# A change to a kernel

A Trainium2 kernel in Tile. Each change is traced through the code before it is run; then its result is given, and at the end why.

## The inputs

From the reference program:

~~~python
D_MODEL = 1024
BATCH = 1
SEQ = 512
DEPTH = 1
N_META = 16
CHUNK = 128
PAD = CHUNK - N_META
RET_HEADS = 4
RET_DK = D_MODEL // RET_HEADS
RET_DV = 2 * RET_DK
SB_HEADS = D_MODEL // 64
SB_DH = 64
D_FF = -(-8 * D_MODEL // (3 * 256)) * 256
ROPE_BASE = 10000.0
NORM_EPS = 1e-6
GN_EPS = 1e-5
PROJ_SPLIT = (
    RET_HEADS * RET_DK,
    RET_HEADS * RET_DK,
    RET_HEADS * RET_DV,
    RET_HEADS * RET_DV,
    SB_HEADS * SB_DH,
    SB_HEADS * SB_DH,
    SB_HEADS * SB_DH,
    D_MODEL,
    D_MODEL,
)
PROJ_WIDTH = sum(PROJ_SPLIT)
HEAD_DIM = 64
MIX_WIDTH = D_MODEL
W_A = MIX_WIDTH // 2
W_B = MIX_WIDTH - W_A
N_HEADS_A = W_A // HEAD_DIM
N_HEADS_B = W_B // HEAD_DIM
CONV_A_WIDTH = 3
CONV_B_WIDTH = 31
IN_PROJ_WIDTH = 3 * W_A + 2 * W_B
D_FF_2 = ((8 * D_MODEL // 3 + 255) // 256) * 256
RMS_EPS = 1e-6
LN_EPS = 1e-5
_drawn_inputs = setup_inputs
def setup_inputs(seed=0):
    out = dict(first_inputs(seed))
    for name, value in second_inputs(seed + 1).items():
        if name != "x":
            out[name + "_2"] = value
    return out
def setup_inputs(seed=0):
    import zlib
    import numpy as np
    out = dict(_drawn_inputs(seed))
    spreads = {}
    factors = {'norm_mix_post': 2.669,
     'norm_ffn_pre': 2.716,
     'norm_ffn_post': 12.965,
     'conv_b_bias_2': 43.416,
     'ln_b_gain_2': 155.24,
     'ln_b_bias_2': 200.0,
     'pre_mix_norm_2': 4.566,
     'post_mix_norm_2': 15.38,
     'pre_ffn_norm_2': 3.675,
     'post_ffn_norm_2': 17.784,
     'meta_tokens_2': 2.678}
    for name, (base, spread) in spreads.items():
        noise = np.random.default_rng([zlib.crc32(name.encode()), seed]).standard_normal(out[name].shape)
        drawn = base * np.exp(spread * noise) if base else spread * noise
        out[name] = __import__('jax').numpy.asarray(drawn.astype(out[name].dtype))
    for name, factor in factors.items():
        out[name] = (out[name] * factor).astype(out[name].dtype)
    return out
~~~

## The kernel

This version passes the check below. Parts that the changes do not touch are left out, as marked.

~~~python
from contextlib import ExitStack
import numpy as np
import concourse.bass as bass
import concourse.tile as tile
from concourse import mybir
from concourse.masks import make_identity
F32 = mybir.dt.float32
F32R = mybir.dt.float32r
BF16 = mybir.dt.bfloat16
AF = mybir.ActivationFunctionType
ALU = mybir.AluOpType
PSUM = bass.MemoryType.PSUM
# ... lines 13 to 16 left out
H_R = 4
# ... lines 18 to 26 left out
def _blk(name, r0, nk, c0, ncol):
    return ("B", name, r0, nk, c0, ncol)
def _feat(name, c0):
    return _blk(name, 0, 8, c0, 128)
def make_plan():
    p = []
    for kk in range(2):
        p.append(_blk("w_in", 512 * kk, 4, SV, 256))
# ... lines 35 to 44 left out
    for h in range(H_R):
# ... lines 46 to 48 left out
        if h > 0:
            for mm in range(4):
                p.append(("R", "w_ret_out", 512 * (h - 1), mm))
        for base in (RV, RG):
            for b in range(2):
                for kk in range(2):
                    p.append(_blk("w_in", 512 * kk, 4, base + 512 * h + 256 * b, 256))
    for mm in range(4):
        p += [_feat("w_in", GA + 256 * mm), _feat("w_in", GA + 256 * mm + 128)]
        p.append(("R", "w_ret_out", 512 * (H_R - 1), mm))
    for k in range(8):
        p.append(_blk("w_out", 128 * k, 1, 0, 1024))
# ... lines 61 to 63 left out
    for hf in range(2):
        for kk in range(11):
            p.append(_blk("w_ffn_out", 256 * kk, 2, 512 * hf, 512))
# ... lines 67 to 73 left out
    for k in range(8):
        p.append(_blk("w_out_2", 128 * k, 1, 0, 1024))
# ... lines 76 to 78 left out
    for hf in range(2):
        for kk in range(11):
            p.append(_blk("w_down_2", 256 * kk, 2, 512 * hf, 512))
    return p
def pack_weights(inputs, plan):
    out = np.empty((len(plan), 128, 1024), np.float32)
    for i, s in enumerate(plan):
# ... lines 86 to 94 left out
def shape_constants():
    half = D // H_R // 2
# ... lines 97 to 99 left out
    log_g = np.log1p(-(2.0 ** (-5.0 - np.arange(H_R))))[:, None, None]
    s = np.arange(128)[None, :, None]
    t = np.arange(T)[None, None, :]
    scale = (D // H_R) ** -0.5
# ... lines 104 to 111 left out
        self.after, self.ring = after, ring
class Order:
    def __init__(self):
        self.now, self.n, self.tasks = 0.0, 0, []
        self.clock, self.ready, self.used = {}, {}, {}
        self.banks = {}
        self.waiting, self.readers, self.maker = [], {}, {}
    def op(self, engine, cost, outs, ins):
        t = max([self.clock.get(engine, 0.0)] + [
            self.ready.get(x.tensor.name, 0.0) + (210.0 if self.maker.get(x.tensor.name) == engine == "vec" else 130.0)
            for x in ins] + [u + 130.0 for x in ins for e, u in self.banks.get(x.tensor.name, {}).items() if e != engine]) + cost
# ... lines 123 to 127 left out
        for x in outs:
            self.maker[x.tensor.name] = engine
            self.ready[x.tensor.name] = t + (2200.0 if engine == "dma" else 0.0)
    def left(self, *tiles):
        return max(0.0, max(self.ready.get(x.tensor.name, 0.0) for x in tiles) + 100.0 - self.now)
# ... lines 133 to 171 left out
    def at(self, e):
        return max([e.after] + [self.ready.get(x.tensor.name, 0.0) + 130.0 for x in e.ins])
# ... lines 174 to 183 left out
    def dispatch(self):
# ... lines 185 to 189 left out
        for engine in ("act", "vec"):
            while True:
                free = max(self.clock.get(engine, 0.0), self.now)
# ... lines 193 to 207 left out
class Engine:
    def __init__(self, engine, order, name):
        self.engine, self.order, self.name = engine, order, name
    def cost(self, op, out, ins, kw):
# ... lines 212 to 216 left out
        if self.name == "act":
            extra = sum(100.0 for k in ("accum_out", "scale", "bias") if hasattr(kw.get(k), "tensor"))
# ... lines 219 to 236 left out
class Ring:
    def __init__(self, pool, order, bufs):
        self.pool, self.order, self.bufs, self.live = pool, order, bufs, []
    def tile(self, shape, dt, **kw):
        if len(self.live) == self.bufs:
            old = self.live.pop(0)
            self.order.force(self.order.readers.pop(old, []))
            self.order.now = max(self.order.now, self.order.used.get(old, 0.0) + 100.0)
# ... lines 245 to 247 left out
    def free(self):
        od, live = self.order, self.live
        return len(live) < self.bufs or (all(e.done for e in od.readers.get(live[0], []))
                                         and od.used.get(live[0], 0.0) + 100.0 <= od.now)
class Stream:
    def __init__(self, sync, act, vec, order, raw, pool_hi, pool_lo, src, plan, n_raws):
        self.sync, self.act, self.vec, self.order, self.raw, self.pools, self.src, self.plan = sync, act, vec, order, raw, (pool_hi, pool_lo), src, plan
        self.n_raws = n_raws
        self.n_raw = self.n_split = self.n_got = 0
        self.raws, self.parts, self.place = {}, {}, {}
    def load(self, upto):
        while self.n_raw < min(upto, len(self.plan)):
            t = self.raw.tile([128, 1024], F32, tag="wr", name="wr")
# ... lines 261 to 263 left out
    def split(self, upto, wait=True):
        while self.n_split < min(upto, len(self.plan)):
# ... lines 266 to 268 left out
            pools = self.place.get(n, self.pools)
            hi = pools[0].tile([128, 1024], F32R, tag="wh", name="wh")
            lo = pools[1].tile([128, 1024], F32R, tag="wl", name="wl")
            slack = 5000.0 * (n - self.n_got + 1) - SLACK
# ... lines 273 to 283 left out
    def ahead(self, n):
        self.split(self.n_got + n, wait=False)
    def get(self, spec, ahead=2):
        assert self.plan[self.n_got] == spec, (self.plan[self.n_got], spec)
        self.split(self.n_got + 1)
        hi, lo, work = self.parts.pop(self.n_got)
        self.order.force(work)
        self.n_got += 1
        self.split(self.n_got + ahead, wait=False)
        return hi, lo
def body(tc, io, plan):
    nc = tc.nc
    with ExitStack() as ctx:
        pers = ctx.enter_context(tc.tile_pool(name="pers", bufs=1))
        rawp = ctx.enter_context(tc.tile_pool(name="rawp", bufs=3))
        whp = ctx.enter_context(tc.tile_pool(name="whp", bufs=4))
        wlp = ctx.enter_context(tc.tile_pool(name="wlp", bufs=4))
        gpool = ctx.enter_context(tc.tile_pool(name="gpool", bufs=2))
        stat = ctx.enter_context(tc.tile_pool(name="stat", bufs=8))
        ctx.enter_context(tc.manual_schedule())
# ... lines 304 to 306 left out
        ws = Stream(sync, act, vec, od, rawp, whp, wlp, io["w"], plan, 3)
# ... lines 308 to 312 left out
        def stall(*xs):
            for x in xs:
                if not x.tensor.name.startswith(PARTWISE):
                    od.now = max(od.now, od.ready.get(x.tensor.name, 0.0) + 100.0)
        def mm(out, a, b, start, stop):
# ... lines 318 to 320 left out
            od.ready[out.tensor.name] = od.now
# ... lines 322 to 325 left out
        def transpose(out, x):
# ... lines 327 to 330 left out
            od.ready[out.tensor.name] = od.now
# ... lines 332 to 340 left out
        def rstd_var(v, P=128):
# ... lines 342 to 344 left out
        def rstd(a, b, P=128):
# ... lines 346 to 353 left out
        def to_hT(hn, P, col0, pspool, tag, extra=None):
# ... lines 355 to 365 left out
        def pre_norm(x, P, g, col0, work, pspool, tag="t", extra=None, bufs=2):
# ... lines 367 to 379 left out
        def when_norm(x, P, g, col0, into, after=0.0):
# ... lines 381 to 410 left out
        def half(src, g, t, into, then):
# ... lines 412 to 415 left out
            def mult():
                vec.tensor_tensor(t, src, g, op=ALU.mult)
                then(s)
            od.when("act", STEP, (src,), square, (src, t), into)
        def finish(c, t, s, dst, then, into):
# ... lines 421 to 425 left out
            def add(i, r):
# ... lines 427 to 429 left out
                if not left[0]:
                    then(c, into)
# ... lines 432 to 438 left out
        def xfeat(spec, P, act=None, act0=NM):
            w = ws.get(spec)
            ps = P.tile([128, 512], F32, tag="mm", name="ps_x")
            featT(w, [(ps, act0, T)], act or hT)
            return ps
        def lfeat(spec, P, then=None):
            w = ws.get(spec)
            out = []
            for i in range(2):
                ps = P.tile([128, 512], F32, tag="mm", name="ps_l")[:, 0:HALF]
                featT(w, [(ps, HALF * i, HALF)], hT)
                if then:
                    then(i, ps)
# ... lines 452 to 462 left out
        def nat_block(base, emit_x, emit_m, P, amid=None, ahead=2):
            w = []
            for kk in range(2):
                c = ws.get(_blk("w_in", 512 * kk, 4, base, 256), ahead)
                w.append([x.rearrange("p (k c) -> p k c", c=256) for x in c])
            for c in range(4):
                ps = P.tile([128, 512], F32, tag="mm", name="ps_n")
# ... lines 470 to 476 left out
                ps = P.tile([128, 512], F32, tag="mm", name="ps_m")
# ... lines 478 to 491 left out
        mwork = mixer1.enter_context(tc.tile_pool(name="mwork", bufs=1))
        mst = mixer1.enter_context(tc.tile_pool(name="mstp", bufs=1)).tile([128, 8, 48], F32R, name="mst")
        front = ExitStack()
        F = front.enter_context(tc.tile_pool(name="F", bufs=1, side="right"))
# ... lines 496 to 499 left out
        ws.load(1)
        sync.dma_start(out=x0[1], in_=io["x"][128:256])
        ws.load(2)
# ... lines 503 to 507 left out
        ws.load(3)
# ... lines 509 to 520 left out
        def open_ysb():
            p = ysb_stack.enter_context(tc.tile_pool(name="ysbp", bufs=1, side="right"))
            ysb.extend([p.tile([128, 8, 512], F32R, name="ysb_hi"), p.tile([128, 8, 512], F32R, name="ysb_lo")])
            sgp.append(ysb_stack.enter_context(tc.tile_pool(name="sgp", bufs=5, side="right")))
# ... lines 525 to 528 left out
        with tc.tile_pool(name="S", bufs=2) as S, tc.tile_pool(name="SC", bufs=1) as SC, \
                tc.tile_pool(name="SZ", bufs=2, space=PSUM) as SZ, tc.tile_pool(name="SP", bufs=1, space=PSUM) as SP, \
                tc.tile_pool(name="SP2", bufs=3, space=PSUM) as SP2:
            PA, PR, PZ, P2 = Ring(SP, od, 1), Ring(SP, od, 2), Ring(SZ, od, 2), Ring(SP2, od, 3)
            def warm_up(n):
                ps = P2.tile([128, 512], F32, tag="mm", name="ps_w")
# ... lines 535 to 543 left out
            def norm_ahead(c):
# ... lines 545 to 547 left out
                if c in (1, 3):
                    ws.ahead((c + 1) // 2)
# ... lines 550 to 555 left out
            ws.split(1)
# ... lines 557 to 559 left out
            ws.split(2)
# ... lines 561 to 576 left out
                be = S.tile([128, L], F32, tag="be", name="be", bufs=4)
# ... lines 578 to 659 left out
            def stick(spacing):
                na, nb, part, started = 0, 0, 0, -1e9
                while st["heads"] < 16:
# ... lines 663 to 666 left out
                    elif nb in bes and od.ready[bes[nb].tensor.name] + 500.0 <= od.now and PR.free() and len(heads) < 2:
# ... lines 668 to 687 left out
                pv = P2.tile([128, 512], F32, tag="mm", name="ps_v")
# ... lines 689 to 694 left out
                pm = P2.tile([128, 512], F32, tag="mm", name="ps_v")
                transpose(pm[0:NM, 0:128], vT[:, 0:NM])
                stack(vm, 64, 32, pm[0:NM, 0:128])
            for p in range(8):
# ... lines 699 to 729 left out
                def ready(p, x, parts):
                    while not all_done(parts):
                        yield 150.0
                    yield od.left(*x[0], *x[1], x[2])
                    qkv[p] = x
                od.spawn(ready(p, (q, k, klo) + vs[p], parts))
                if 1 <= p < 7:
                    vT = S.tile([128, L], F32, tag="vT", name="vT", bufs=1)
                    lfeat(_feat("w_in", SV + 128 * (p + 1)), P2,
                          lambda i, ps: act.activation(vT[:, cs(HALF * i, HALF)], ps, AF.Copy))
                    turning = od.later(od.left(vT), lambda p=p, vT=vT: turn_v(p + 1, vT))
            for m in range(5):
                gate_b(m, P2)
            od.done(stick_task)
        macc = mixer1.enter_context(tc.tile_pool(name="macc", bufs=1))
        msb = macc.tile([128, 8, 512], F32, name="msb")
        with tc.tile_pool(name="BP", bufs=4, space=PSUM) as BP:
            for m in range(8):
                ps = xfeat(_feat("w_sb_out", 128 * m), BP, act=ysb, act0=0)
                vec.tensor_tensor(msb[:, m], sgb.pop(m), ps, op=ALU.mult)
                if m < 3:
                    gate_b(m + 5, BP)
        ysb_stack.close()
        macc2 = mixer1.enter_context(tc.tile_pool(name="macc2", bufs=1))
        ret = macc2.tile([128, 8, 512], F32, name="ret")
        yT = [macc2.tile([128, 4, 512], F32R, name=n) for n in ("yT_hi", "yT_lo")]
        sga = macc2.tile([128, 2, 512], F32, name="sga")
        rp, rs = ExitStack(), ExitStack()
        R2 = rp.enter_context(tc.tile_pool(name="R2", bufs=1, space=PSUM))
        RP = rp.enter_context(tc.tile_pool(name="RP", bufs=4, space=PSUM))
        R = rs.enter_context(tc.tile_pool(name="R", bufs=1))
        rot = R.tile([128, 2, L], F32, name="rot")
        sync.dma_start(out=rot, in_=io["rot"])
        cos, sin = rot[:, 0], rot[:, 1]
        rvm, sM = zeroed(R, [80, 512], 2)
        off = [0, 512, 896, 1152]
        def rotate(ps1, ps2, dst, c0, s0, n):
            ts = []
            for a, b in ((ps1, cos), (ps2, sin), (ps1, sin), (ps2, cos)):
                t = R.tile([128, 512], F32, tag="tA", name="rt", bufs=6)
                vec.tensor_tensor(t[:, 0:n], a, b[:, cs(c0, n)], op=ALU.mult)
                ts.append(t[:, 0:n])
            vec.tensor_tensor(ts[0], ts[0], ts[1], op=ALU.subtract)
            act.activation(dst[0][:, 0, cs(s0, n)], ts[0], AF.Copy)
            vec.tensor_tensor(ts[2], ts[2], ts[3], op=ALU.add)
            act.activation(dst[0][:, 1, cs(s0, n)], ts[2], AF.Copy)
            for d in range(2):
                vec.tensor_tensor(dst[1][:, d, cs(s0, n)], ts[2 * d], dst[0][:, d, cs(s0, n)].bitcast(F32),
                                        op=ALU.subtract)
        def scores(q, k, sT, dec, decm):
            for j in (0, 1, 2, 3, -1):
                t0, r = max(j, 0) * 128, (16 if j < 0 else 128)
                k0 = 0 if j < 0 else NM + 128 * j
                n = T - t0
                ps = R2.tile([128, 512], F32, tag="s", name="ps_s")
                for d in range(2):
                    mm3(ps[0:r, 0:n], pr(k, A, d, cs(k0, r)), pr(q, A, d, slice(t0, T)), d == 0, d == 1)
                tA = R.tile([128, 512], F32, tag="tA", name="ts", bufs=6)
                vec.tensor_tensor(tA[0:r, 0:n], ps[0:r, 0:n], (decm if j < 0 else dec)[0:r, 0:n], op=ALU.mult)
                if j < 0:
                    stack(sM, 32, 64, tA[0:16])
                else:
                    split(sT[0][:, cs(off[j], n)], sT[1][:, cs(off[j], n)], tA[:, 0:n])
                yield max(2500.0, od.left(ps))
        def outputs(sT, v, y):
            for i in range(4):
                ps = R2.tile([128, 512], F32, tag="y", name="ps_y", bufs=2)
                for j in range(i + 1):
                    mm3(ps, pr(sT, A, cs(off[j] + 128 * (i - j), 128)), pr(v, A, j, A), j == 0, False)
                mm(ps, sM[:, cs(128 * i, 128)], rvm, False, True)
                bn = small("bn", 6)
                vec.bn_stats(bn, ps)
                mv = small("mv", 2)
                vec.bn_aggr(mv, bn)
                r = rstd(mv[:, 1:2], None)
                yield od.left(r)
                vec.tensor_scalar(y[:, i], ps, mv[:, 0:1], r, op0=ALU.subtract, op1=ALU.mult)
                yield 300.0
        def turn(y):
            for c in range(4):
                ps = R2.tile([128, 512], F32, tag="t", name="ps_t")
                for e in range(4):
                    transpose(ps[:, cs(128 * e, 128)], y[:, c, cs(128 * e, 128)])
# ... lines 813 to 820 stand in the diff
                    od.tick()
                    mm3(ps, pr(w, A, m2, e, A), pr(yT, A, e, A), e == 0, e == 3)
                then(2 * mm_ + m2, ps)
        def ret_first(m, ps):
            act.activation(ret[:, m], ps, AF.Copy)
        def ret_add(m, ps):
            vec.tensor_tensor(ret[:, m], ret[:, m], ps, op=ALU.add)
        turned = None
        for h in range(H_R):
            dec = R.tile([128, T], F32, tag="dec", name="dec")
            sync.dma_start(out=dec, in_=io["dec"][h])
            decm = R.tile([16, T], F32, tag="decm", name="decm")
            sync.dma_start(out=decm, in_=io["decm"][h])
            q = [R.tile([128, 2, T], F32R, tag="qk", name="rq", bufs=4) for _ in range(2)]
            k = [R.tile([128, 2, L], F32R, tag="qk", name="rk", bufs=4) for _ in range(2)]
            ps1 = xfeat(_feat("w_in", RQ + 256 * h), RP)
            ps2 = xfeat(_feat("w_in", RQ + 256 * h + 128), RP)
            rotate(ps1, ps2, q, NM, 0, T)
            ps1 = lfeat(_feat("w_in", RK + 256 * h), RP)
            ps2 = lfeat(_feat("w_in", RK + 256 * h + 128), RP)
            for i in range(2):
                rotate(ps1[i], ps2[i], k, HALF * i, HALF * i, HALF)
            if h > 0:
                od.done(turned)
                for mm_ in range(4):
                    ret_out(h - 1, mm_, ret_add if h > 1 else ret_first, RP)
            v = [R.tile([128, 4, 512], F32R, tag=n, name=n) for n in ("rv_hi", "rv_lo")]
            sT = [R.tile([128, 1280], F32R, tag=n, name=n) for n in ("sT_hi", "sT_lo")]
            scored = od.spawn(scores(q, k, sT, dec, decm), od.left(k[1]))
            for b in range(2):
                bs = cs(256 * b, 256)
                nat_block(RV + 512 * h + 256 * b,
                          lambda c, ps: split(v[0][:, c, bs], v[1][:, c, bs], ps),
                          lambda m: stack(rvm[:, bs], 64, 32, m), RP)
            od.done(scored)
            y = R.tile([128, 4, 512], F32, tag="y", name="y")
            made = od.spawn(outputs(sT, v, y), od.left(sT[1], sM, v[1], rvm))
            gates = []
            def emit_g(c, ps):
                t = R.tile([128, 512], F32, tag="tA", name="tg", bufs=6)[:, 0:256]
                act.activation(t, ps, AF.Sigmoid)
                vec.tensor_tensor(t, t, ps, op=ALU.mult)
                def gate(bs=bs):
                    vec.tensor_tensor(y[:, c, bs], y[:, c, bs], t, op=ALU.mult)
                if made[3]:
                    gate()
                else:
                    gates.append(gate)
            for b in range(2):
                bs = cs(256 * b, 256)
                nat_block(RG + 512 * h + 256 * b, emit_g, None, RP)
                if b == 0:
                    od.done(made)
                    for f in gates:
                        f()
            turned = od.spawn(turn(y), od.left(y))
        def gate_a(m, pool):
            ps = xfeat(_feat("w_in", GA + 128 * m), pool)
            act.activation(sga[:, m % 2], ps, AF.Sigmoid)
        gate_a(0, RP)
        gate_a(1, RP)
        od.done(turned)
        rs.close()
        rp.close()
        P = Ring(ctx.enter_context(tc.tile_pool(name="P", bufs=6, space=PSUM)), od, 6)
        PT = Ring(ctx.enter_context(tc.tile_pool(name="PT", bufs=2, space=PSUM)), od, 2)
        resp = ctx.enter_context(tc.tile_pool(name="resp", bufs=1, side="right"))
# ... lines 888 to 893 stand in the diff
            sync.dma_start(out=h_res[:, c], in_=io["x"][128 * c:128 * c + 128])
        def ret_last(m, ps):
            t = ME.tile([128, 512], F32, tag="t", name="tm")
            vec.tensor_tensor(t, ret[:, m], ps, op=ALU.add)
            vec.tensor_tensor(t, t, sga[:, m % 2], op=ALU.mult)
            vec.tensor_tensor(t, t, msb[:, m], op=ALU.add)
            split(mT[0][:, m], mT[1][:, m], t)
        for mm_ in range(4):
# ... lines 902 to 908 stand in the diff
        NP, NH = Ring(NW, od, 2), Ring(NW, od, 2)
        late, closers = [], []
        def settle():
            while late:
                od.finish(late.pop(0))
            while closers:
                closers.pop(0)()
        def run_tiles(tiles, first, between={}):
            def prep(n):
                spec, wide, post = tiles[n]
                w = ws.get(spec, min(2, 3 - n) if n < first else 2)
                if wide:
                    ps = [P.tile([128, 512], F32, tag="mm", name="ps")[:, 0:HALF] for _ in range(2)]
                    return w, ps, [(ps[0], 0, HALF), (ps[1], HALF, HALF)]
                ps = P.tile([128, 512], F32, tag="mm", name="ps")
                return w, ps, [(ps[:, 0:256], NM, 256), (ps[:, 256:512], NM + 256, 256)]
            while len(late) > 2:
                od.finish(late.pop(0))
            st = []
            for n in range(first):
                st.append(prep(n))
                featT(st[n][0], st[n][2][0:1], hT)
            settle()
            for n in range(first):
                featT(st[n][0], st[n][2][1:2], hT)
                tiles[n][2](st[n][1])
                ws.ahead(min(n + 1, 2))
            for n in range(first, len(tiles)):
                if n in between:
                    between[n]()
                w, ps, outs = prep(n)
                if not tiles[n][1]:
                    outs = [(ps, NM, T)]
                featT(w, outs, hT)
                tiles[n][2](ps)
        def norm_next(g):
            return lambda c, into: when_norm(h_res[:, c], 128, g, NM + 128 * c, into)
# ... lines 946 to 951 stand in the diff
                w, ps, pn, done = [], {}, {}, {}
                k1 = 4 if ready else 8
                def open_ps(c):
                    for hf in range(2):
                        ps[c, hf] = P.tile([128, 512], F32, tag="mm", name="ps_o")
                def step(c, hf, k):
                    od.tick()
                    mm3(ps[c, hf], pr(act, A, k, cs(128 * c, 128)), pr(w[k], A, cs(512 * hf, 512)), k == 0, k == 7)
                def close(c, hf):
                    if hf == 0:
                        pn[c] = NP.tile([128, 1024], F32, tag="pn", name="pn")
                        late.append([])
                    t, into = [pn[c][:, cs(512 * i, 512)] for i in range(2)], late[-1]
                    def both(s):
                        done.setdefault(c, []).append(s)
                        if len(done[c]) == 2:
                            finish(c, t, done[c], h_res[:, c], norm_next(gpre), into)
                    half(ps[c, hf], gpost[:, cs(512 * hf, 512)], t[hf], into, both)
# ... lines 970 to 982 stand in the diff
                        if c == 2:
                            open_ps(3)
                            for k in range(k1):
                                step(3, 0, k), step(3, 1, k)
                    elif c >= first:
                        open_ps(c)
                    for hf in range(2):
                        for k in range(0 if c >= first and not ready else k1, 8):
# ... lines 991 to 997 stand in the diff
            gT = (gp.tile([128, FT, 512], F32R, name="gg_hi"), gp.tile([128, FT, 512], F32R, name="gg_lo"))
            fi = ExitStack()
            hold = {}
            def ftile():
                if "fi" not in hold:
                    hold["fi"] = Ring(fi.enter_context(tc.tile_pool(name="FI", bufs=4, side="right")), od, 4)
                return hold["fi"].tile([128, 512], F32, tag="ff", name="ff")
            def on_a(f):
                def post(ps):
                    sa = ftile()
                    act.activation(sa, ps, AF.Silu)
                    hold[f] = sa
                return post
            def on_b(f):
                def post(ps):
                    gt = ftile()
                    vec.tensor_tensor(gt, hold.pop(f), ps, op=ALU.mult)
                    act.activation(gT[0][:, f], gt, AF.Copy)
                    od.when("vec", 5000.0, (gT[0],), lambda: vec.tensor_tensor(
                        gT[1][:, f], gt, gT[0][:, f].bitcast(F32), op=ALU.subtract), (gt,), lows)
                return post
            tiles, lows = [], []
            for f in range(FT):
                tiles.append((names[0](f), False, on_a(f)))
                tiles.append((names[1](f), False, on_b(f)))
            run_tiles(tiles, 4)
            od.force(lows)
            gpost = load_g(gi_post)
            then = then()
            f0 = []
            for hf in range(2):
                ps = [P.tile([128, 512], F32, tag="mm", name="ps_o") for _ in range(4)]
                end = 11 - (tail if hf else 0)
                def step(c, kk, w):
                    for k2 in range(2):
                        od.tick()
                        k = 2 * kk + k2
                        mm3(ps[c], pr(gT, A, k, cs(128 * c, 128)), pr(w, A, cs(512 * k2, 512)), k == 0, k == 21)
                for kk in range(end):
                    w = ws.get(_blk(names[2], 256 * kk, 2, 512 * hf, 512), 2 if kk < end - 1 else 1)
                    for c in range(4):
                        step(c, kk, w)
                w = [ws.get(_blk(names[2], 256 * kk, 2, 512 * hf, 512), min(2, 3 - kk + end) if hf else 1) for kk in range(end, 11)]
                for c in range(4):
                    for kk in range(end, 11):
                        step(c, kk, w[kk - end])
                        if hf and c == 3:
                            ws.ahead(min(4 - tail + kk + 1 - end, 2))
                    if hf == 0:
                        f0.append([ftile()])
                        half(ps[c], gpost[:, 0:512], f0[c][0], None, f0[c].append)
                    else:
                        pn = NP.tile([128, 1024], F32, tag="pn", name="pn")[:, 0:512]
                        late.append([])
                        t, s0 = f0[c]
                        half(ps[c], gpost[:, 512:1024], pn, late[-1], lambda s, c=c, t=t, s0=s0, pn=pn, into=late[-1]: finish(
                            c, [t, pn], [s0, s], h_res[:, c], then, into))
            closers.append(fi.close)
            G.close()
        out_proj("w_out", mT, 1, 2, 2)
        mt_stack.close()
        def to_block2():
            g = load_g(4)
            xm = NP.tile([128, 1024], F32, tag="pn", name="xm")
            sync.dma_start(out=xm[:NM], in_=io["meta2"])
            late.append([])
            when_norm(xm[:NM], NM, g, 0, late[-1], od.now + 20000.0)
            return norm_next(g)
        ffn((lambda f: _feat("w_ffn_in", 128 * f), lambda f: _feat("w_ffn_in", 2816 + 128 * f), "w_ffn_out"), 3, to_block2)
        mixer2 = ExitStack()
        YP = mixer2.enter_context(tc.tile_pool(name="YP", bufs=1))
        Y = (YP.tile([128, 8, T], F32R, name="Y_hi"), YP.tile([128, 8, T], F32R, name="Y_lo"))
        M = mixer2.enter_context(tc.tile_pool(name="M", bufs=1))
        W = mixer2.enter_context(tc.tile_pool(name="MW", bufs=2))
        WZ = Ring(mixer2.enter_context(tc.tile_pool(name="WZ", bufs=3)), od, 3)
        lns = {}
        cp = M.tile([128, 4, 37], F32, name="cp")
        sync.dma_start(out=cp, in_=io["cp"])
        gpad = M.tile([128, 4, 14 + L], F32, name="gpad")
        pool.memset(gpad[:, :, 0:14], 0.0)
# ... lines 1078 to 1092 left out
        def conv_chain(i):
            js = [j for j in range(31) if j not in on_pe.get(i, ())]
# ... lines 1095 to 1101 left out
        def next_tap():
# ... lines 1103 to 1108 left out
            if not now and not conv["open"]:
                conv["part"] += 1
                for c in {2: (0, 1), 3: (2, 3)}.get(conv["part"], ()):
# ... lines 1112 to 1116 left out
        def diagonals():
            DG = dg.enter_context(tc.tile_pool(name="DG", bufs=1, side="right"))
# ... lines 1119 to 1132 left out
                ps = P.tile([128, 512], F32, tag="mm", name="ps_c")
# ... lines 1134 to 1140 left out
        def norm_b(c):
# ... lines 1142 to 1173 left out
            od.when("pe", STEP, (), first, (), into, od.ready[z.tensor.name] + 130.0, PT)
# ... lines 1175 to 1237 left out
        tiles = []
# ... lines 1239 to 1257 left out
def kernel(**inputs):
# ... lines 1259 to 1261 left out
    plan = make_plan()
    rot, dec, decm, mask = shape_constants()
    arrays = {
        "w": pack_weights(inputs, plan),
# ... lines 1266 to 1275 left out
    io = {k[3:]: nc.dram_tensor(k, a.shape, mybir.dt.from_np(a.dtype), kind="ExternalInput").ap() for k, a in arrays.items()}
    io["out"] = nc.dram_tensor("out_0_dram", (T, D), F32, kind="ExternalOutput").ap()
    with tile.TileContext(nc) as tc:
        body(tc, io, plan)
    r = run_bass_kernel_spmd(nc, [arrays], core_ids=[0])
    return r.results[0]["out_0_dram"].reshape(1, T, D)
~~~

## The check

Each version is built for the chip and then run in the instruction-level simulator with its race detector on. The run must end, and the outputs must be finite and agree with the reference within bounds. A version can fail by a data race, a semaphore race, a deadlock, NaN or inf, wrong values, a read of memory that it has not written, or a refusal by the build. The simulator fills memory that was never written with NaN and refuses most reads of bytes that still belong to an earlier tile. Tile gives a tile its slot at its first write; tiles of one tag take their slots in the order in which the code first writes them, while other ready work may be reordered; a deadlock over slots is found when the kernel is built.

## Change 1, to the kernel above

~~~diff
--- before.py
+++ after.py
@@ -813,8 +813,8 @@
                 split(yT[0][:, :, cs(128 * c, 128)], yT[1][:, :, cs(128 * c, 128)],
                       ps.rearrange("p (e t) -> p e t", e=4))
                 yield max(1500.0, od.left(yT[1]))
-        def ret_out(h, mm_, then, RP):
-            w = [x.rearrange("p (m k c) -> p m k c", m=2, k=4) for x in ws.get(("R", "w_ret_out", 512 * h, mm_))]
+        def ret_out(h, mm_, then, RP, ahead=2):
+            w = [x.rearrange("p (m k c) -> p m k c", m=2, k=4) for x in ws.get(("R", "w_ret_out", 512 * h, mm_), ahead)]
             for m2 in range(2):
                 ps = RP.tile([128, 512], F32, tag="mm", name="ps_r")
                 for e in range(4):
@@ -888,6 +888,9 @@
         h_res = resp.tile([128, 4, 1024], F32, name="h_res")
         mt_stack, me_stack = ExitStack(), ExitStack()
         mtp = mt_stack.enter_context(tc.tile_pool(name="mtp", bufs=1, side="right"))
+        early = mt_stack.enter_context(tc.tile_pool(name="early", bufs=2, side="right"))
+        for k in (3, 4):
+            ws.place[plan.index(_blk("w_out", 128 * k, 1, 0, 1024))] = (early, early)
         ME = me_stack.enter_context(tc.tile_pool(name="ME", bufs=4))
         mT = [mtp.tile([128, 8, 512], F32R, name=n) for n in ("mT_hi", "mT_lo")]
         for c in range(4):
@@ -902,7 +905,7 @@
             if mm_:
                 gate_a(2 * mm_, P)
                 gate_a(2 * mm_ + 1, P)
-            ret_out(H_R - 1, mm_, ret_last, P)
+            ret_out(H_R - 1, mm_, ret_last, P, 2 if mm_ < 3 else 5)
         me_stack.close()
         mixer1.close()
         NW = ctx.enter_context(tc.tile_pool(name="NW", bufs=2))
@@ -946,6 +949,7 @@
         def out_proj(name, act, gi_post, gi_pre, first, ready=None, before=None):
             gpost, gpre = load_g(gi_post), load_g(gi_pre)
             kept = 4 if ready else ws.n_split - ws.n_got
+            spare = 4 - sum(ws.n_got + k not in ws.place for k in range(kept))
             with tc.tile_pool(name="OW", bufs=8 - kept) as OW:
                 for k in range(kept, 8):
                     ws.place[ws.n_got + k] = (OW, OW)
@@ -970,13 +974,13 @@
                 for c in range(first):
                     open_ps(c)
                 for k in range(k1):
-                    w.append(ws.get(_blk(name, 128 * k, 1, 0, 1024), 2))
+                    w.append(ws.get(_blk(name, 128 * k, 1, 0, 1024), 2 if ready else min(2, 7 - k + spare)))
                     if before:
                         before(k)
                     for c in range(first):
                         step(c, 0, k), step(c, 1, k)
                 for k in range(k1, 8):
-                    w.append(ws.get(_blk(name, 128 * k, 1, 0, 1024), 4 - kept if k == 7 else 1))
+                    w.append(ws.get(_blk(name, 128 * k, 1, 0, 1024), spare if k == 7 else 1))
                 for c in range(4):
                     if ready:
                         ready(c)
@@ -991,7 +995,7 @@
                             step(c, hf, k)
                         close(c, hf)
                     if c == 2:
-                        ws.ahead(2 if ready else 4 - kept)
+                        ws.ahead(2 if ready else spare)
         def ffn(names, gi_post, then, tail=4):
             G = ExitStack()
             gp = G.enter_context(tc.tile_pool(name="G", bufs=1))
~~~

### Trace

1. The diff, in order.
- `ret_out` gains `ahead=2` and passes it to `ws.get`: weight lookahead, tags `wr`, `wh`, `wl`.
- A pool `early` (bufs=2, right side, in `mt_stack`); `ws.place` sends `w_out` blocks 3 and 4 there.
- The last `ret_out` call passes 5, the others 2.
- `out_proj` computes `spare` from `kept` and `ws.place`.
- The `k1` loop's lookahead becomes `min(2, 7 - k + spare)` without `ready`; the `k == 7` and `c == 2` lookaheads use `spare`.

2. Is `plan.index` right, and is the place set in time? `_blk("w_out", 128 * k, 1, 0, 1024)` is appended once per k; `w_out_2` has another name, so the index is unique. When the place is set, the last get was `gate_a(1)`, with at most 2 blocks split past it. The plan still holds four `("R", ...)` blocks and six features before `w_out`. `pools = self.place.get(n, self.pools)` is therefore consulted for these two blocks after the entry exists.

3. Slots in `early`. `split` allocates `hi` with tag `wh` and `lo` with tag `wl`, each [128, 1024] F32R, 4096 bytes. Two tags with two slots take 16384 bytes per partition. Block 3 takes one slot of each tag and block 4 the other. Nothing else is placed there, so no slot is reused and no wait arises within the pool.

4. Does 16 KiB fit while `macc`, `macc2` and `mwork` are still open? The pool R was just closed, and it stood on top of that same set. R in bytes: `rot` 2·528·4 = 4224 (L = 528); `rvm` and `sM` 4096; `dec` and `decm` 4096; `qk` 4·4224 = 16896; `rv` 16384; `sT` 10240; `y` 8192; `tA` 6·2048 = 12288. The total is 76416. The new phase has `h_res` 16384, `mtp` 32768, `early` 16384 and `ME` 4·2048 = 8192, together 73728. That is 2688 below what R already held over the same lower pools, so it fits wherever R fitted. The split between left and right does not matter, since the free space is one gap between the two stacks.

5. Closing order. `early` opens after `mtp` on the right in the same stack. `ME`, `NW` and `OW` are on the default side, and `FI` opens only in `ffn`. `mt_stack.close()` comes after `out_proj`, whose `step` calls have emitted every matmul on w[3] and w[4]. Last in, first out holds, and no read follows the close.

6. Lookahead of 5: do the main slots suffice? At the last `ret_out`, `R3` is the current block. `split` goes up to `n_got + 5`, which is `w_out` 0 to 4. In `whp` and `wlp` (4 slots each) that puts R3, 0, 1 and 2; blocks 3 and 4 go to `early`. Block 2 displaces the block before R3, that of `gate_a(7)`. Its matmuls were emitted in `xfeat` before this `ret_out` call, so the slot's release does not depend on later PE work. Could block 1 or 0 need R3's slot? No: four live blocks fill exactly four slots.

7. The raw ring has 3 slots, and five blocks may be requested ahead. Is a raw slot overwritten before its deferred split reads it? `split` is called with `wait=False`, and the lines that stop or load (266 to 268, 273 to 283) are left out. The printed `kept = ... ws.n_split - ws.n_got` shows that the number actually split is taken as it comes. On the printed lines no unprotected reuse can be shown: Tile orders a raw slot's new DMA behind its readers.

8. Accounting in `out_proj` for each outcome. With kept = 5, blocks 0, 1, 2 are not in `ws.place`, so spare = 4 − 3 = 1; OW has 3 slots for blocks 5, 6, 7. With kept = 4, blocks 0 to 2 count, so spare = 1; OW has 4 slots for 4 to 7, and the loop overwrites block 4's entry. With kept = 3, spare = 1 and OW has 5. With kept = 2, spare = 2 and OW has 6, and blocks 3 and 4 are both rerouted to OW while `early` stays unused. In each case the block count equals the slot count, and `spare` is computed before the loop adds entries for the later blocks.

9. Is a main slot requested too soon? All eight `w` are read until c = 3, so a feed-forward block may use only the `spare` slots. At get k, `n_got` stands at k+1, and the target is at most k + 1 + 7 − k + spare = 8 + spare. For spare = 1: k = 0 targets block 3, already split; k = 3 targets 6, so block 5 goes to OW; k = 6 gives min(2, 2), target 9; k = 7 gives min(2, 1), target 9. One `w_ffn_in` block lands in the main pools, in R3's slot, whose matmuls are long emitted. The old constant 2 at k = 7 would have asked for a second; the cap removes that.

10. `c == 2` calls `ws.ahead(spare)` with `n_got` at 8, so the target is again 8 + spare: nothing beyond. With `ready`, `kept` is 4, none of those indices is in place, spare is 0, and the old `4 - kept` was also 0. The conditional keeps 2 in the `k1` loop, where k1 = 4. Block 2 of `w_out_2` is thus unchanged.

11. After `out_proj`, `run_tiles` gets the first feature block with ahead 2. The slots it reuses belong to `w_out` 0 to 2, and all their PE reads are emitted by the end of `out_proj`. No circular wait appears.

12. Operands: the `early` tiles have the shape and dtype of the others, are written by the same split work, and `self.order.force(work)` in `get` places those writes before the first matmul. Addresses inherited from R or older right-side pools are released to Tile's tracking.

13. Weighing: the riskiest new access is the five-deep split against the four main slots and the three raw ones. The main slots close on the count R3 + 3 and on `spare` capping the target at 8 + spare; the raw side rests on unseen lines but shows no fault. The space sum closes at 73728 against 76416. The forecast is that the version passes, with the residual risk in a slot deadlock.

Verdict before the run: it passes the check (chance of passing: 83 in 100).

### Result

The version passed the check.

## Why change 1 passed

A near version deadlocked:

~~~text
DeadlockException: Deadlock detected!
Tile wh_8750 (needed by I-8752, InstActivation from kernel.py::235) is waiting for a slot of tag 'wh' (without tag= or offset=, a tile's tag is its name) of pool 'whp' (bufs=4); all of that tag's slots are held by wh_8529, wh_8561, wh_8605, wh_8732.
Tile wr_8754 (needed by I-8755, InstDMACopy from kernel.py::235) is waiting for a slot of tag 'wr' (without tag= or offset=, a tile's tag is its name) of pool 'rawp' (bufs=3); all of that tag's slots are held by wr_8700, wr_8718, wr_8736.
[cut]
~~~

From that version to this one:

~~~diff
--- before.py
+++ after.py
@@ -814,6 +814,6 @@
                       ps.rearrange("p (e t) -> p e t", e=4))
                 yield max(1500.0, od.left(yT[1]))
-        def ret_out(h, mm_, then, RP):
-            w = [x.rearrange("p (m k c) -> p m k c", m=2, k=4) for x in ws.get(("R", "w_ret_out", 512 * h, mm_))]
+        def ret_out(h, mm_, then, RP, ahead=2):
+            w = [x.rearrange("p (m k c) -> p m k c", m=2, k=4) for x in ws.get(("R", "w_ret_out", 512 * h, mm_), ahead)]
             for m2 in range(2):
                 ps = RP.tile([128, 512], F32, tag="mm", name="ps_r")
@@ -890,4 +890,6 @@
         mtp = mt_stack.enter_context(tc.tile_pool(name="mtp", bufs=1, side="right"))
         early = mt_stack.enter_context(tc.tile_pool(name="early", bufs=2, side="right"))
+        for k in (3, 4):
+            ws.place[plan.index(_blk("w_out", 128 * k, 1, 0, 1024))] = (early, early)
         ME = me_stack.enter_context(tc.tile_pool(name="ME", bufs=4))
         mT = [mtp.tile([128, 8, 512], F32R, name=n) for n in ("mT_hi", "mT_lo")]
@@ -904,10 +906,5 @@
                 gate_a(2 * mm_, P)
                 gate_a(2 * mm_ + 1, P)
-            ret_out(H_R - 1, mm_, ret_last, P)
-            if mm_ == 2:
-                for k in (3, 4):
-                    ws.place[plan.index(_blk("w_out", 128 * k, 1, 0, 1024))] = (early, early)
-            if mm_ == 3:
-                ws.ahead(5)
+            ret_out(H_R - 1, mm_, ret_last, P, 2 if mm_ < 3 else 5)
         me_stack.close()
         mixer1.close()
@@ -978,5 +975,5 @@
                     open_ps(c)
                 for k in range(k1):
-                    w.append(ws.get(_blk(name, 128 * k, 1, 0, 1024), 2))
+                    w.append(ws.get(_blk(name, 128 * k, 1, 0, 1024), 2 if ready else min(2, 7 - k + spare)))
                     if before:
                         before(k)
~~~

The place most likely to break is the weight lookahead inside `out_proj`. Without `ready`, `k1` is 8, and every step with c ≥ `first` still reads all eight `w`. `w_out` blocks 0 to 2 therefore keep three of the four `whp` slots until the last `step` calls. With blocks 3 and 4 in `early`, `spare` is 1, so only one `w_ffn_in` block may enter the main pools. At k = 7, `min(2, 7 - k + spare)` gives 1, so `split` stops at 8 + 1 blocks.

The near version passed 2 there, reaching 8 + 2. Its message fits: `wh_8750` waits on `whp`, whose slots are held by four tiles. These are likely `w_out` 0 to 2 (8529, 8561, 8605) and the first `w_ffn_in` block (8732); the message does not name their contents. The split activation that needs `wh_8750` waits for PE reads emitted later. Those reads likely wait on evacuations queued behind it on the same engine. `wr_8754` is likely a consequence.

The kernel before the change used lookahead 2 safely: its lookahead allowed at most two `w_out` blocks in the main pools beforehand, leaving two slots. The rule comes from the code's slot counts and the message. Moving the five-deep request from `ws.ahead(5)` into `get` keeps the same target, so it likely does not decide; it was not run alone.

On a chip. No chip run of this version is shown, and a pass in the simulator leaves that open.

The trace in hindsight. Step 9 decided it: it shows the target held at 8 + `spare` and says the old constant 2 at k = 7 "would have asked for a second", which is the near version's deadlock. Steps 8 and 11 support it. One slip in step 9: "k = 0 targets block 3" should be target 3, which covers blocks 0 to 2. Recounted and correct: 76416, 73728 and 2688 bytes in step 4 (L taken as 528), and the `spare` values in step 8. Step 7 rests on left-out lines of `load` and `split`; the pass settles that doubt for the simulator. Step 13 names the five-deep split as the riskiest access, while the near run points to the capped lookahead, which the same step also cites.

To carry over. When a change keeps more weight blocks alive in a shared slot pool, recount every later lookahead against the slots left free until those blocks' last reads, including fixed constants at the loop's final trip.
